# A change to a kernel

A Trainium2 kernel in raw Bass for eight cores. Each change is traced through the code before it is run; then its result is given, and at the end why.

## The inputs

From the reference program:

~~~python
D_MODEL = 1024
BATCH = 8
SEQ = 2048
DEPTH = 1
N_ATTN_HEADS = 8
HEAD_DIM = 64
D_ATTN = N_ATTN_HEADS * HEAD_DIM
D_POOL = D_MODEL - D_ATTN
POOL_WINDOWS = (2, 4, 8, 16)
N_POOL_GROUPS = len(POOL_WINDOWS)
POOL_GROUP_DIM = D_POOL // N_POOL_GROUPS
D_MIX = D_ATTN + D_POOL
D_IN_PROJ = 3 * D_ATTN + D_POOL
MOBA_BLOCK = 256
MOBA_TOPK = 3
Q_CHUNK = 128
ROPE_THETA = 10000.0
D_FF = ((8 * D_MODEL // 3 + 127) // 128) * 128
CONV_WIDTH = 3
RMS_EPS = 1e-6
NEG_INF = -1e30
kernel_name = "hybrid_moba_pool_convffn_layer"
def setup_inputs(seed: int = 0) -> dict:
    key = jax.random.key(seed)
    ks = jax.random.split(key, 16)
    f32 = jnp.float32
    def nrm(k, shape, scale):
        return jax.random.normal(k, shape, f32) * scale
    return {
        "x": nrm(ks[0], (BATCH, SEQ, D_MODEL), 1.0),
        "norm_mix_pre": 1.0 + nrm(ks[1], (DEPTH, D_MODEL), 0.05),
        "w_in": nrm(ks[2], (DEPTH, D_MODEL, D_IN_PROJ), D_MODEL ** -0.5),
        "w_pool": nrm(ks[3], (DEPTH, N_POOL_GROUPS, POOL_GROUP_DIM, POOL_GROUP_DIM), POOL_GROUP_DIM ** -0.5),
        "b_pool": nrm(ks[4], (DEPTH, D_POOL), 0.01),
        "pool_scale": 1.0 + nrm(ks[5], (DEPTH, D_POOL), 0.1),
        "w_out": nrm(ks[6], (DEPTH, D_MIX, D_MODEL), D_MIX ** -0.5),
        "norm_mix_post": 1.0 + nrm(ks[7], (DEPTH, D_MODEL), 0.05),
        "norm_ffn_pre": 1.0 + nrm(ks[8], (DEPTH, D_MODEL), 0.05),
        "w_up": nrm(ks[9], (DEPTH, D_MODEL, 2 * D_FF), D_MODEL ** -0.5),
        "conv_w": nrm(ks[10], (DEPTH, CONV_WIDTH, 1, 2 * D_FF), CONV_WIDTH ** -0.5),
        "conv_b": nrm(ks[11], (DEPTH, 2 * D_FF), 0.01),
        "w_down": nrm(ks[12], (DEPTH, D_FF, D_MODEL), D_FF ** -0.5),
        "norm_ffn_post": 1.0 + nrm(ks[13], (DEPTH, D_MODEL), 0.05),
    }
~~~

## The kernel

This version passes the check below. Parts that the changes do not touch are left out, as marked.

~~~python
import heapq
import numpy as np
from contextlib import ExitStack
import concourse.bass as bass
import concourse.mybir as mybir
from concourse.bass_utils import run_bass_kernel_spmd
from concourse.alu_op_type import AluOpType as ALU
F32 = mybir.dt.float32
BF16 = mybir.dt.bfloat16
AF = mybir.ActivationFunctionType
AX = mybir.AxisListType
S = 2048
D = 1024
NT = 16
NG = 4
H = 8
DH = 64
DFF = 2816
NPAIR = 22
NEG = -30000.0
EPS = 1e-6
SCALE = DH ** -0.5
COMPUTE = ("pe", "act", "dve", "pool")
P_ATT, P_PREP, P_SEC1, P_FFN = 0, 1000000, 2000000, 3000000
class Buf:
    def __init__(self, excl=False):
        self.w = []
        self.r = []
        self.pw = []
        self.excl = excl
        self.use = None
    def rd(self):
        return self.w + self.r if self.excl else list(self.w)
    def wr_new(self):
        deps = self.r + self.w
        self.pw = deps
        self.w = []
        self.r = []
        return list(deps)
    def wr_more(self):
        return list(self.pw)
    def all(self):
        return self.r + self.w
class Use:
    def __init__(self, cands):
        self.cands = cands
        self.ids = None
        self.ops = []
        self.left = 0
        self.b = [Buf(excl=True) for _ in cands[0]]
        for b in self.b:
            b.use = self
class Sched:
    LAT = {("act", "pe"): 0.145, ("dve", "pe"): 0.145, ("pool", "pe"): 0.145, ("pe", "act"): 0.3, ("pe", "dve"): 0.272,
# ... lines 55 to 57 left out
    SLACK = {"pool": 0.4}
    RATE = 320000.0
    CAST = 215000.0
    def __init__(self, nc, st):
        self.nc = nc
        self.st = st
        self.streams = {e: [] for e in COMPUTE + ("sp",)}
        self.sems = {e: st.enter_context(nc.semaphore("s_" + e)) for e in COMPUTE}
        self.dsem = {}
        self.ops = []
        self.order = 0
        self.base = 0
    def _collect(self, eng, rd, wr, wp, deps):
        ds = list(deps)
        for b in rd:
            ds += b.rd()
        for b in wr:
            ds += b.wr_new()
        for b in wp:
            ds += b.wr_more()
            if eng == "pe":
                ds += [h for h in b.w if "pe" in h["alts"]]
        return ds
    def _add(self, o, raw, rd, wr, wp, prio=None):
        seen = set()
# ... lines 83 to 123 left out
    def op(self, eng, fn, rd=(), wr=(), wp=(), deps=(), n=512, kind=None, slack=None):
        raw = self._collect(eng, rd, wr, wp, deps)
        alts = {eng: (fn,) + self.cost(eng, n, kind)}
        o = dict(kind="op", sig=False, seq=0, alts=alts, slack=0.15 if slack is None else slack)
        return self._add(o, raw, rd, wr, wp)
    def either(self, fns, n, kinds=None, **kw):
        o = self.op("act", None, n=n, **kw)
        o["alts"] = {e: (fns[e],) + self.cost(e, n, (kinds or {}).get(e)) for e in fns}
        return o
    def dma(self, queue, key, pairs, rd=(), wr=(), wp=(), deps=(), nbytes=524288, cast=False, prio=None):
        raw = self._collect(queue, rd, wr, wp, deps)
        if key not in self.dsem:
            self.dsem[key] = [self.st.enter_context(self.nc.semaphore("d_" + key)), 0]
        fn = lambda e: [e.dma_start(out=o_, in_=i_) for (o_, i_) in pairs]
        o = dict(kind="dma", key=key, sig=False, seq=0, slack=0.0, ndma=len(pairs), nbytes=nbytes, cast=cast,
                 alts={queue: (fn, (0.62 if queue == "pool" else 0.45) * len(pairs), 0.0)})
        return self._add(o, raw, rd, wr, wp, prio)
    def schedule(self):
# ... lines 142 to 150 left out
        wait = {e: [] for e in self.streams}
# ... lines 152 to 167 left out
        while done < len(ops):
# ... lines 169 to 227 left out
            for u in o["uses"]:
# ... lines 229 to 232 left out
                if u.left == 0:
                    for w in blocked:
                        heapq.heappush(wait["pe"], (t, w["prio"], w["idx"], w))
                    blocked = []
            for u in users[id(o)]:
                rdy = ready[id(u)]
                for ue in rdy:
# ... lines 240 to 243 left out
                    else:
                        lat = self.LAT.get((e, ue), 0.12)
                    lat += self.SLACK.get(e, 0.0) + (u["slack"] if ue == "pe" and e != "pe" else 0.0)
                    rdy[ue] = max(rdy[ue], fin + lat)
                remaining[id(u)] -= 1
# ... lines 249 to 255 left out
    def emit(self, block):
        self.schedule()
        for e, s in self.streams.items():
            for o in s:
                best = {}
                o["deps"] = []
                for d in o["raw"]:
                    if d["kind"] == "dma":
                        o["deps"].append(d)
                    elif not (d["eng"] == "pe" and e == "pe"):
                        if d["eng"] not in best or best[d["eng"]]["pos"] < d["pos"]:
                            best[d["eng"]] = d
                for d in best.values():
                    d["sig"] = True
                    o["deps"].append(d)
        keyq = {}
# ... lines 272 to 283 left out
        def make(eng):
            def body(e):
                waited = {}
                for o in self.streams[eng]:
                    need = {}
                    for d in o["deps"]:
                        k = "d_" + d["key"] if d["kind"] == "dma" else d["eng"]
                        if k not in need or need[k][1] < d["seq"]:
                            need[k] = (d["sem"], d["seq"])
# ... lines 293 to 303 left out
        block.sync(make("sp"))
        block.gpsimd(make("pool"))
        block.scalar(make("act"))
        block.vector(make("dve"))
        block.tensor(make("pe"))
LAST = {}
def build():
    nc = bass.Bass("TRN2", target_bir_lowering=False)
    def din(name, shape):
        return nc.dram_tensor(name, list(shape), F32, kind="ExternalInput").ap()
# ... lines 314 to 325 left out
    hm_d = din("hm", [128, 4])
    blk_d = din("blkind", [8, S])
    poolc_d = din("poolc", [128, 2048])
    idtri_d = din("idtri", [128, 2, 128])
    out_d = nc.dram_tensor("out", [S, D], F32, kind="ExternalOutput").ap()
    x1_d = nc.dram_tensor("x1s", [S, D], F32, kind="Internal").ap()
    with ExitStack() as st:
        MEM = st.enter_context(nc.sbuf_tensor("MEM", [128, 53184], F32))
        top = [0]
        def carve(n):
            a = top[0]
            top[0] += n
            assert top[0] <= 53184, top[0]
            return a
        def f32v(a, n):
            return MEM[:, a:a + n]
        def b16v(a, n):
            return MEM[:, a:a + n].bitcast(BF16)
        aWIN, aKT, aQT, aVA, aHY = carve(8192), carve(8192), carve(4096), carve(6144), carve(8192)
        aXS, aXN, aRP, aST, aGP, aPL, aPT = carve(4096), carve(1024), carve(4096), carve(1536), carve(1024), carve(2816), carve(2048)
        wqk = [b16v(aWIN + i * 1024, 1024).rearrange("p (c n) -> p c n", c=8) for i in range(4)]
# ... lines 347 to 351 left out
        KT = [b16v(aKT + i * 2048, 2048).rearrange("p (h n) -> p h n", h=8) for i in range(4)]
        wst = [f32v(a, 2048).rearrange("p (c n) -> p c n", c=8) for a in (aKT + 2048, aKT + 4096, aKT + 6144, aQT + 2048, aXS, aXS + 2048)]
        QT = [b16v(aQT + i * 2048, 2048).rearrange("p (h n) -> p h n", h=8) for i in range(2)]
        gbuf = [b16v(aST + i * 512 if i < 3 else (aKT + (i - 3) * 512 if i < 19 else aQT + 2048 + (i - 19) * 512), 512)
                for i in range(NPAIR)]
        VA = b16v(aVA, 4224).rearrange("p (t h n) -> p t h n", t=NT, h=H)
        yb = [b16v(aVA + 5184 + i * 256, 256).rearrange("p (q n) -> p q n", q=4) for i in range(2)]
        wd = [b16v(aVA + c * 512 if c < 12 else aWIN + (c - 12) * 512, 512) for c in range(NPAIR)]
        HY = b16v(aHY, 8192).rearrange("p (c n) -> p c n", c=8)
# ... lines 361 to 371 left out
        PT = [b16v(aPT + i * 256, 256) for i in range(8)]
        wu = [b16v(a, 1024).rearrange("p (c n) -> p c n", c=8) for a in (aPL, aPL + 1024, aQT, aQT + 1024, aPT, aPT + 1024)]
        aCS = carve(128)
        cst = b16v(aCS, 128).rearrange("p (a n) -> p a n", a=2)
# ... lines 376 to 378 left out
        rs = [sm[:, 48 + 16 * i:64 + 16 * i] for i in range(3)]
        rv = [sm[:, 96 + 16 * i:112 + 16 * i] for i in range(3)]
        mhalf = sm[:, 144:145]
        pbs = sm[:, 148:152]
        aMK = carve(192)
        mk = f32v(aMK, 192).rearrange("p (a q j) -> p a q j", a=3, q=8)
        colp = f32v(carve(8), 8)
        hm = f32v(carve(4), 4)
        ksum = f32v(carve(4), 4).rearrange("p (s j) -> p s j", s=2)
        kmD = b16v(carve(64), 64).rearrange("p (g s h j) -> p g s h j", g=2, s=2, h=4)
        rec = f32v(carve(32), 32).rearrange("p (i j) -> p i j", i=8)
        gcol = f32v(carve(8), 8)
        aGM = carve(256)
        gm = f32v(aGM, 256)
        MBT = MEM[0:64, aGM:aGM + 256].bitcast(BF16)
        aT8 = carve(256)
        top8 = f32v(aT8, 256).rearrange("p (a j) -> p a j", j=8)
        MB = b16v(carve(128), 128)
        aCW, aHL = aT8, aMK
        cwb = f32v(aCW, 176).rearrange("p (c k) -> p c k", c=44)
        halo = f32v(aHL, 88).rearrange("p (c k) -> p c k", c=44)
        corr = f32v(aHL + 88, 88).rearrange("p (c k) -> p c k", c=44)
        PS = [st.enter_context(nc.psum_tensor("ps%d" % i, [128, 1024], F32)) for i in range(4)]
        bk = [PS[i // 2][:, (i % 2) * 512:(i % 2) * 512 + 512] for i in range(8)]
        bkh = [b.bitcast(BF16) for b in bk]
        ALL8 = [(i,) for i in range(8)]
        HI4 = [(i,) for i in range(4, 8)]
        QKB, PVB = [(0,), (1,)], [(2,), (3,)]
        HIP = [(4, 5), (6, 7)]
        ALLP = [(2 * i, 2 * i + 1) for i in range(4)]
        rest = [ALL8]
        block = st.enter_context(nc.Block())
        sc = Sched(nc, st)
        op, dma = sc.op, sc.dma
        B = {}
        def buf(name):
            if name not in B:
                B[name] = Buf()
            return B[name]
        def W(first, b):
            return dict(wr=[b]) if first else dict(wp=[b])
        sc.base = P_PREP
        cstf = f32v(aT8, 256)
        op("pool", lambda e: e.memset(mhalf, -0.5), wr=[buf("mhalf")], n=1, kind="set")
        op("act", lambda e: e.activation(out=sm[:, 145:146], in_=mhalf, func=AF.Exp), rd=[buf("mhalf")], wr=[buf("tl")], n=1)
        ones = float(np.array([0x3F803F80], np.uint32).view(np.float32)[0])
        def va_ones(half, deps=()):
            op("dve", lambda e: e.memset(MEM[:, aVA + 2112 * half:aVA + 2112 * half + 2112].rearrange(
                "p (a n) -> p a n", n=33)[:, :, 32:33], ones), wr=[buf("VAones%d" % half)], deps=deps, n=64)
        va_ones(0)
        op("dve", lambda e: e.memset(kmD, 0.0), wr=[buf("kmD")], n=128)
        def load_x(tt, deps=()):
            s = tt % 4
            dma("sp", "fx%d" % s, [(xs[s], x_d[tt * 128:(tt + 1) * 128, :])], wr=[buf("xs%d" % s)], deps=deps)
        def load_rope(G, deps=()):
            s = G % 2
            dma("sp", "rp%d" % s, [(rpt[s], rope_d[G])], wr=[buf("rp%d" % s)], deps=deps)
        xsrc = {}
        for tt in range(NT):
            xsrc[tt] = (xs[tt % 4], buf("xs%d" % (tt % 4)))
        for i in range(3):
            xsrc[4 + i] = (f32v(aVA + 2112 + 1024 * i, 1024), buf("x%d" % (4 + i)))
        xsrc[7] = (f32v(aGP, 1024), buf("x7"))
        def first_x(tt, deps=()):
            return dma("sp", "xf%d" % tt, [(xsrc[tt][0], x_d[tt * 128:(tt + 1) * 128, :])], wr=[xsrc[tt][1]], deps=deps)
        WCH = [("qk", i) for i in (0, 2, 1, 3)] + [("vu", i) for i in range(4)]
        wslot = [0, 1, 2, 3, 4, 5, 0, 1]
        wst_al = {}
        def load_w(n):
            kind, i = WCH[n]
            src = w_qk_d[i] if kind == "qk" else w_vu_d[i]
            k = wslot[n]
            dma("sp", "ws%d" % k, [(wst[k], src)], wr=[buf("ws%d" % k)], deps=wst_al.get(n, ()), nbytes=1048576)
        def cast_w(n):
            kind, i = WCH[n]
            st_, sb = wst[wslot[n]], buf("ws%d" % wslot[n])
            for c in range(8):
                dst = wqk[i][:, c, :] if kind == "qk" else wvu[i // 2][:, c, (i % 2) * 256:(i % 2) * 256 + 256]
                db = buf("wqk%d" % i) if kind == "qk" else buf("wvu%d" % i)
                first = c == 0
                sc.either(dict(
                    dve=lambda e, c=c, dst=dst: e.tensor_scalar(out=dst, in0=st_[:, c, :], scalar1=gcol[:, c:c + 1],
                                                                scalar2=None, op0=ALU.mult),
                    act=lambda e, c=c, dst=dst: e.activation(out=dst, in_=st_[:, c, :], func=AF.Copy,
                                                             scale=gcol[:, c:c + 1])),
                    256, dict(dve="x2", act="sb"), rd=[sb, buf("gcol")], **W(first, db))
        for tt in range(4):
            first_x(tt)
            if tt == 0:
                dma("sp", "cst", [(cstf, idtri_d.rearrange("p a n -> p (a n)"))], wr=[buf("top8")], nbytes=131072)
        op("dve", lambda e: e.tensor_copy(out=MEM[:, aCS:aCS + 128].bitcast(BF16), in_=cstf), rd=[buf("top8")], wr=[buf("cst")],
           n=256)
        dma("sp", "c0", [(gcol, gcol_d)], wr=[buf("gcol")], nbytes=4096)
        load_w(0)
        load_w(1)
        dma("sp", "rp0", [(rpt[0], rope_d[0])], wr=[buf("rp0")])
        dma("sp", "c1", [(colp, colp_d), (hm, hm_d)], wr=[buf("c1")], nbytes=8000)
        for n in range(2, 4):
            load_w(n)
        def rsqrt(i, tt):
            v, y, s = rv[i][:, tt:tt + 1], rs[i][:, tt:tt + 1], sq[i][:, tt:tt + 1]
            op("pool", lambda e: e.tensor_scalar(out=v, in0=s, scalar1=1.0 / D, scalar2=EPS, op0=ALU.mult, op1=ALU.add),
               rd=[buf("sq%d_%d" % (i, tt))], wr=[buf("rv%d_%d" % (i, tt))], kind="one")
            op("pool", lambda e: e.tensor_tensor(out=y, in0=v, in1=mhalf, op=ALU.pow),
               rd=[buf("rv%d_%d" % (i, tt)), buf("mhalf")], wr=[buf("rs%d_%d" % (i, tt))], kind="pow")
            return buf("rs%d_%d" % (i, tt))
        hT_b = [buf("hT%d" % t) for t in range(NT)]
        yT_b = [buf("yT%d" % g) for g in range(NG)]
# ... lines 487 to 489 left out
        def prep_norm(tt):
            xa, xab = xsrc[tt]
            xi = tt if tt < 4 else tt % 2
            xb = buf("xn%d" % xi)
            op("act", lambda e: e.activation(out=xn[xi], in_=xa, func=AF.Square, accum_out=sq[0][:, tt:tt + 1]),
               rd=[xab], wr=[xb, buf("sq0_%d" % tt)], n=1024, kind="acc")
            rb = rsqrt(0, tt)
            sc.either(dict(
                dve=lambda e: e.tensor_scalar(out=xn[xi], in0=xa, scalar1=rs[0][:, tt:tt + 1], scalar2=None, op0=ALU.mult),
                act=lambda e: e.activation(out=xn[xi], in_=xa, func=AF.Copy, scale=rs[0][:, tt:tt + 1])),
                1024, dict(dve="x2", act="sb"), rd=[xab, rb], wr=[xb])
            return lambda: transposes(tt, xb, hT_b[tt], xi, 0.0 if tt < 4 else 0.8)
        def transposes(tt, xb, dst_b, xi, slack):
            u = Use(rest[0])
            for c in range(8):
                tr = op("pe", lambda e, c=c: e.transpose(out=bkh[u.ids[0]][:, c * 128:(c + 1) * 128],
                                                    in_=xn[xi][:, c * 128:(c + 1) * 128], identity=ident),
                   rd=[xb, buf("cst")], n=128, slack=slack, **W(c == 0, u.b[0]))
            def src():
                return bkh[u.ids[0]].rearrange("p (c n) -> p c n", c=8)
            dst = HY[:, :, tt * 128:(tt + 1) * 128]
            sc.either(dict(act=lambda e: e.copy(out=dst, in_=src()), dve=lambda e: e.tensor_copy(out=dst, in_=src())),
                      1024, dict(dve="x2"), rd=u.b, wr=[dst_b])
            return tr
        def qk_unit(G, kind, hg):
            wi = (0 if kind == "k" else 2) + hg
            bb = [Use(rest[0]), Use(rest[0])]
            for s in range(2):
                for c in range(8):
                    op("pe", lambda e, c=c, s=s: e.matmul(bk[bb[s].ids[0]], lhsT=wqk[wi][:, c, s * 128:(s + 1) * 128],
                                                          rhs=HY[:, c, G * 512:(G + 1) * 512], start=(c == 0), stop=(c == 7)),
                       rd=[buf("wqk%d" % wi)] + hT_b[4 * G:4 * G + 4], **W(c == 0, bb[s].b[0]))
            rb = buf("rp%d" % (G % 2))
            t_b = [buf("rt%d" % i) for i in range(4)]
            for i, (s, a) in enumerate(((0, 0), (0, 1), (1, 1), (1, 0))):
                op("dve", lambda e, i=i, s=s, a=a: e.tensor_tensor(out=rtmp[i], in0=bk[bb[s].ids[0]], in1=rpt[G % 2][:, a, :],
                                                                  op=ALU.mult),
                   rd=[bb[s].b[0], rb], wr=[t_b[i]])
            k_ = nstg[0] % 3
            nstg[0] += 1
            sb_ = [buf("stg%d_%d" % (k_, s)) for s in range(2)]
            op("pool", lambda e: e.tensor_tensor(out=stg[k_][0], in0=rtmp[0], in1=rtmp[2], op=ALU.subtract),
               rd=[t_b[0], t_b[2]], wr=[sb_[0]])
            op("pool", lambda e: e.tensor_tensor(out=stg[k_][1], in0=rtmp[3], in1=rtmp[1], op=ALU.add),
               rd=[t_b[1], t_b[3]], wr=[sb_[1]])
            if kind == "k":
                dst, db = KT[G], buf("KT%d_%d" % (G, hg))
                alias = buf("ws%d" % (G - 1)).all() if G else []
            else:
                dst, db = QT[G % 2], buf("QT%d_%d" % (G % 2, hg))
                alias = buf("ws3").all() if G == 1 else []
            for s in range(2):
                dma("pool" if G == 0 else "sp", "sg%d%d_%d" % (G == 0, k_, s), [(dst[32 * s:32 * s + 32, 4 * hg:4 * hg + 4, :], stg[k_][s])],
                    rd=[sb_[s]], deps=alias, nbytes=131072, **W(s == 0, db))
            if kind == "k":
                for s in range(2):
# ... lines 546 to 548 left out
                    op("dve", lambda e, s=s: e.tensor_tensor(
                        out=kmD[:, hg, s, :, 2 * G:2 * G + 2], in0=ksum[:, s, :].unsqueeze(1).to_broadcast([128, 4, 2]),
                        in1=hm.unsqueeze(2).to_broadcast([128, 4, 2]), op=ALU.mult),
                       rd=[buf("ksum%d" % s), buf("c1")], wp=[buf("kmD")], n=8)
            return k_
        def gating(G, ks):
            u = Use(rest[0])
            def g_v():
                return bk[u.ids[0]][:, 0:256]
            def mT():
                return bkh[u.ids[0]][0:64, 512:1024]
            first = [True]
            for i in range(4):
                for hg in range(2):
                    for s in range(2):
                        op("pe", lambda e, i=i, hg=hg, s=s: e.matmul(
                            g_v()[:, i * 64 + hg * 32:i * 64 + hg * 32 + 32], lhsT=stg[ks[hg]][s][:, i * 128:(i + 1) * 128],
                            rhs=kmD[:, hg, s, :, :].rearrange("p h j -> p (h j)"), start=(s == 0), stop=(s == 1)),
                           rd=[buf("stg%d_%d" % (ks[hg], s)), buf("kmD")], n=64, **W(first[0], u.b[0]))
                        first[0] = False
            def tab(a):
                return mk[:, a, 2 * G:2 * G + 2, :].unsqueeze(2).to_broadcast([128, 2, 16, 8])
            def v4(ap):
                return ap.rearrange("p (q r j) -> p q r j", q=2, r=16)
# ... lines 573 to 578 left out
            gm3 = gm.rearrange("p (a j) -> p a j", j=8)
            op("dve", lambda e: e.tensor_tensor(out=gm3, in0=gm3, in1=top8[:, :, 2:3].to_broadcast([128, 32, 8]), op=ALU.is_ge),
               rd=[tpb], wr=[gmb], n=256)
            op("dve", lambda e: e.tensor_tensor(out=v4(gm), in0=v4(gm), in1=tab(1), op=ALU.mult), rd=[buf("mk")], wr=[gmb], n=256)
            for q in range(2):
                op("dve", lambda e, q=q: e.tensor_tensor(
                    out=MB[:, q * 128:(q + 1) * 128].rearrange("p (i j h) -> p i h j", i=2, h=8),
                    in0=gm[:, q * 128:(q + 1) * 128].rearrange("p (i h j) -> p i h j", i=2, h=8),
                    in1=mk[:, 2, 2 * G + q, :].unsqueeze(1).unsqueeze(1).to_broadcast([128, 2, 8, 8]), op=ALU.add),
                   rd=[gmb, buf("mk")], n=800, **W(q == 0, buf("MB")))
            for i in range(4):
                op("pe", lambda e, i=i: e.transpose(out=mT()[:, i * 128:(i + 1) * 128], in_=MB[:, i * 64:(i + 1) * 64],
                                                    identity=ident),
                   rd=[buf("MB"), buf("cst")], n=128, **W(i == 0, u.b[0]))
            op("dve", lambda e: e.tensor_copy(out=MBT, in_=mT()), rd=u.b, wr=[gmb])
            dma("sp", "mbt", [(QT[G % 2][64:72, :, :], MBT)], rd=[gmb],
                wr=[buf("QTm%d" % (G % 2))], nbytes=60000)
        def vu1(tt, s):
            u = Use(rest[0])
            nh = 2 if tt < 4 else 1
            for hf in range(nh):
                ca, cb = (hf * 256, hf * 256 + 256) if nh == 2 else (0, 512)
                for c in range(8):
                    op("pe", lambda e, c=c, ca=ca, cb=cb: e.matmul(
                        bk[u.ids[0]][:, ca:cb], lhsT=HY[:, c, tt * 128:(tt + 1) * 128], rhs=wvu[s][:, c, ca:cb],
                        start=(c == 0), stop=(c == 7)),
                       rd=[buf("wvu%d" % (2 * s + q)) for q in range(2) if ca < 256 * q + 256 and cb > 256 * q] + [hT_b[tt]],
                       n=cb - ca, **W(hf == 0 and c == 0, u.b[0]))
            if s == 0:
                dst = VA[:, tt, :, 0:64]
                def src():
                    return bk[u.ids[0]].rearrange("p (h n) -> p h n", h=H)
                sc.either(dict(act=lambda e: e.copy(out=dst, in_=src()), dve=lambda e: e.tensor_copy(out=dst, in_=src())),
                          512, rd=u.b, wr=[VA_b[tt]])
            else:
                dst = uring[:, tt % 5, :]
                sc.either(dict(act=lambda e: e.copy(out=dst, in_=bk[u.ids[0]]),
                               dve=lambda e: e.tensor_copy(out=dst, in_=bk[u.ids[0]])),
                          512, rd=u.b, wr=[buf("ur%d" % (tt % 5))])
        op("pool", lambda e: e.tensor_tensor(out=pbs, in0=colp[:, 0:4], in1=colp[:, 4:8], op=ALU.mult), rd=[buf("c1")],
           wr=[buf("pbs")], kind="one")
        def pool_mix(G):
            for g in range(4):
                b = [Use(rest[0]), Use(rest[0])]
                for i in range(4):
                    tt = 4 * G + i
                    op("pe", lambda e, g=g, i=i, tt=tt, b=b: e.matmul(
                        bk[b[0].ids[0]][:, i * 128:(i + 1) * 128], lhsT=uring[:, tt % 5, g * 128:(g + 1) * 128],
                        rhs=poolA[:, 2 if tt == 0 else 0, g, :], start=True, stop=(tt == 0)),
                       rd=[buf("ur%d" % (tt % 5)), buf("poolc")], n=128, **W(i == 0, b[0].b[0]))
                    if tt > 0:
                        op("pe", lambda e, g=g, i=i, tt=tt, b=b: e.matmul(
                            bk[b[0].ids[0]][:, i * 128:(i + 1) * 128], lhsT=uring[:, (tt - 1) % 5, g * 128:(g + 1) * 128],
                            rhs=poolA[:, 1, g, :], start=False, stop=True),
                           rd=[buf("ur%d" % ((tt - 1) % 5)), buf("poolc")], wp=[b[0].b[0]], n=128)
                df = diffs[g % 2]
                op("act", lambda e, df=df, b=b: e.copy(out=df, in_=bk[b[0].ids[0]]), rd=[b[0].b[0]], wr=[buf("df%d" % (g % 2))])
                op("pe", lambda e, g=g, df=df, b=b: e.matmul(bk[b[1].ids[0]], lhsT=wpool[:, g, :], rhs=df, start=True, stop=True),
                   rd=[buf("df%d" % (g % 2)), buf("poolc")], wr=[b[1].b[0]])
                dst = HY[:, 4 + g, G * 512:(G + 1) * 512]
                sc.either(dict(
                    dve=lambda e, g=g, b=b, dst=dst: e.tensor_scalar(
                        out=dst, in0=bk[b[1].ids[0]], scalar1=colp[:, g:g + 1], scalar2=colp[:, 4 + g:5 + g],
                        op0=ALU.add, op1=ALU.mult),
                    act=lambda e, g=g, b=b, dst=dst: e.activation(
                        out=dst, in_=bk[b[1].ids[0]], func=AF.Identity, scale=colp[:, 4 + g:5 + g], bias=pbs[:, g:g + 1])),
                    512, dict(act="ptr", dve="ptr"), rd=[b[1].b[0], buf("c1"), buf("pbs")], wp=[yT_b[G]])
        def attn(G):
            nkt = 4 * G + 4
            nr = 64 if G < 2 else 72
            its = [(h, kt) for h in range(H) for kt in range(nkt)]
            N = len(its)
            qu = [Use(QKB) for _ in its]
            pu = [Use(PVB) for _ in range(H)]
            def qk(n):
                h, kt = its[n]
                nd = kt - 4 * G
                c0 = max(0, nd) * 128
                u = qu[n]
                op("pe", lambda e: e.matmul(bk[u.ids[0]][:, c0:512], lhsT=KT[kt // 4][0:nr, h, (kt % 4) * 128:(kt % 4) * 128 + 128],
                                            rhs=QT[G % 2][0:nr, h, c0:512], start=True, stop=(nd < 0)),
                   rd=[buf("KT%d_%d" % (kt // 4, h // 4)), buf("QT%d_%d" % (G % 2, h // 4))] + (
                       [buf("QTm%d" % (G % 2)), buf("KTind%d" % (kt // 4))] if G > 1 else []), wr=u.b, n=512 - c0)
                if nd >= 0:
                    op("pe", lambda e: e.matmul(bk[u.ids[0]][:, c0:c0 + 128], lhsT=ident, rhs=tri, start=False, stop=True),
                       rd=[buf("cst")], wp=u.b, n=128)
            qk(0)
            qk(1)
            for n in range(N):
                h, kt = its[n]
                c0 = max(0, kt - 4 * G) * 128
                u, pb, p = qu[n], pu[h], n % 8
                op("act", lambda e, c0=c0, u=u, p=p: e.activation(out=PT[p][:, c0:512], in_=bk[u.ids[0]][:, c0:512], func=AF.Exp,
                                                                  scale=SCALE),
                   rd=u.b, wr=[buf("PT%d" % p)], n=512 - c0)
                for qb in range(c0 // 128, 4):
                    op("pe", lambda e, h=h, kt=kt, qb=qb, p=p, pb=pb: e.matmul(
                        bk[pb.ids[0]][:, qb * 65:qb * 65 + 65], lhsT=PT[p][:, qb * 128:qb * 128 + 128], rhs=VA[:, kt, h, 0:65],
                        start=(kt == 0 and qb == 0), stop=(kt == nkt - 1)),
                       rd=[buf("PT%d" % p), VA_b[kt], buf("VAones%d" % (kt // 8))], n=128, **W(kt == 0 and qb == 0, pb.b[0]))
                if n + 2 < N:
                    qk(n + 2)
                if kt == nkt - 1:
                    r, k = h % 2, (h // 2) % 2
                    rcb, ybb = buf("rec%d" % r), buf("yb%d" % k)
                    def pv(pb=pb):
                        return bk[pb.ids[0]][:, 0:260].rearrange("p (q n) -> p q n", q=4)
                    op("dve", lambda e, r=r, pv=pv: e.reciprocal(out=rec[:, r, :], in_=pv()[:, :, 64]),
                       rd=[pb.b[0]], wr=[rcb], n=4, kind="x8")
                    op("dve", lambda e, r=r, k=k, pv=pv: e.tensor_tensor(
                        out=yb[k][:, :, 64 * r:64 * r + 64], in0=pv()[:, :, 0:64],
                        in1=rec[:, r, :].unsqueeze(2).to_broadcast([128, 4, 64]), op=ALU.mult),
                       rd=[pb.b[0], rcb], n=256, **W(r == 0, ybb))
                    if r == 1:
                        tu = Use(HI4)
                        for qb in range(4):
                            op("pe", lambda e, qb=qb, k=k, tu=tu: e.transpose(
                                out=bkh[tu.ids[0]][:, qb * 128:qb * 128 + 128], in_=yb[k][:, qb, :], identity=ident),
                               rd=[ybb, buf("cst")], n=128, slack=0.3, **W(qb == 0, tu.b[0]))
                        dst = HY[:, h // 2, G * 512:(G + 1) * 512]
                        def src(tu=tu):
                            return bkh[tu.ids[0]][:, 0:512]
                        sc.either(dict(act=lambda e, dst=dst, src=src: e.copy(out=dst, in_=src()),
                                       dve=lambda e, dst=dst, src=src: e.tensor_copy(out=dst, in_=src())),
                                  512, dict(dve="x2"), rd=tu.b, wp=[yT_b[G]])
        x1w = [None] * NT
        bulk = []
        def ps(u):
            return PS[u.ids[0] // 2]
        last_sec = []
        def sec1(tt):
            G, s, u = tt // 4, tt % 4, Use(HIP if tt < 12 else ALLP)
            load_x(tt)
            for dh in range(2):
                for c in range(8):
                    mm = op("pe", lambda e, c=c, dh=dh: e.matmul(
                        ps(u)[:, dh * 512:(dh + 1) * 512], lhsT=HY[:, c, tt * 128:(tt + 1) * 128],
                        rhs=w_out_sb[:, c, dh * 512:(dh + 1) * 512], start=(c == 0), stop=(c == 7)),
# ... lines 717 to 722 left out
            op("dve", lambda e: e.scalar_tensor_tensor(out=n1a[tt % 2], in0=ps(u)[:, :], scalar=rs[1][:, tt:tt + 1], in1=g_post,
                                                       op0=ALU.mult, op1=ALU.mult),
               rd=u.b + [rb, buf("g12")], wr=[nb], n=1024)
            op("pool", lambda e: e.tensor_tensor(out=xs[s], in0=n1a[tt % 2], in1=xs[s], op=ALU.add),
               rd=[nb], wr=[xsb], n=1024)
            x1w[tt] = dma("sp", "x1w%d" % s, [(x1_d[tt * 128:(tt + 1) * 128, :], xs[s])], rd=[xsb])
# ... lines 729 to 739 left out
        def load_wu(n):
            s = n % 6
            dma("pool", "wu%d" % s, [(wu[s], w_up_d[n % NPAIR])], wr=[buf("wu%d" % s)], deps=wu_alias[s] if n < 6 else (),
                nbytes=1048576, cast=True)
        def up_section(g, alias_tA, alias_g, extra=None):
            prev = [None]
            halo_al = union(["mk"])
            unit = []
            for p in range(NPAIR):
                first = None
                n = g * NPAIR + p
                ws = n % 6
                for half in range(2):
                    u = 2 * n + half
# ... lines 754 to 756 left out
                    for c in range(8):
                        for tb in range(2):
                            mm = op("pe", lambda e, c=c, half=half, pr=pr, ws=ws, tb=tb: e.matmul(
                                bk[pr.ids[tb]], lhsT=wu[ws][:, c, half * 128:(half + 1) * 128],
                                rhs=HY[:, c, g * 1024 + tb * 512:g * 1024 + tb * 512 + 512],
                                start=(c == 0), stop=(c == 7)),
                               rd=[buf("wu%d" % ws)] + hT2_b[8 * g + 4 * tb:8 * g + 4 * tb + 4],
                               deps=unit + (last_exp if 4 <= u < 8 else []) if c == tb == 0 else (),
                               **W(c == 0, pr.b[tb]))
# ... lines 766 to 789 left out
                def fin(n=n, p=p):
                    tg, tv = (2 * n) % 4, (2 * n + 1) % 4
                    op("act", lambda e: e.activation(out=tA[tg], in_=tA[tg], func=AF.Silu), rd=[tA_b[tg]], wr=[tA_b[tg]],
                       deps=last_exp if n < 4 else (), n=1024, kind="sb")
                    op("pool", lambda e: e.tensor_tensor(out=gbuf[p], in0=tA[tg], in1=tA[tv], op=ALU.mult),
                       rd=[tA_b[tg], tA_b[tv]], wr=[g_b[p]], deps=alias_g(p) if g == 0 else (), n=1024)
                if prev[0] is not None:
# ... lines 797 to 802 left out
        def last_tile(p, s):
            nb = [buf("n1b%d" % (i + 2)) for i in range(2)]
            for i in range(2):
                nb[i].r = buf("n1b%d" % i).all()
            n1, acc = n1b[1], [sq[1][:, 0:1], sq[1][:, 1:2]]
            part = rv[1][:, 0:1]
            for hf in range(2):
                cs = slice(hf * 512, hf * 512 + 512)
                op("act", lambda e, cs=cs, hf=hf: e.activation(out=n1b[0][:, cs], in_=ps(p)[:, cs], func=AF.Square,
                                                               accum_out=acc[hf]),
                   rd=[p.b[hf]], wr=[buf("sqx%d" % hf)], deps=buf("n1b0").all(), n=512, kind="acc")
                op("dve", lambda e, cs=cs: e.tensor_tensor(out=n1[:, cs], in0=ps(p)[:, cs], in1=g_fpost[:, cs], op=ALU.mult),
                   rd=[p.b[hf], buf("g3")], wr=[nb[hf]], deps=buf("n1b1").all(), n=512)
            op("pool", lambda e: e.tensor_scalar(out=part, in0=acc[0], scalar1=1.0 / D, scalar2=EPS, op0=ALU.mult, op1=ALU.add),
               rd=[buf("sqx0")], wr=[buf("part")], kind="one")
            op("pool", lambda e: e.tensor_scalar(out=rv[1][:, 1:2], in0=acc[1], scalar1=1.0 / D, scalar2=part, op0=ALU.mult,
                                                 op1=ALU.add), rd=[buf("sqx1"), buf("part")], wr=[buf("rvx")], kind="one")
            op("pool", lambda e: e.tensor_tensor(out=rs[1][:, 0:1], in0=rv[1][:, 1:2], in1=mhalf, op=ALU.pow),
               rd=[buf("rvx"), buf("mhalf")], wr=[buf("rsx")], kind="pow")
            for hf in range(2):
                cs = slice(hf * 512, hf * 512 + 512)
                fb = buf("fin%d" % hf)
                op("dve", lambda e, cs=cs: e.scalar_tensor_tensor(out=xs[s][:, cs], in0=n1[:, cs], scalar=rs[1][:, 0:1],
                                                                  in1=xs[s][:, cs], op0=ALU.mult, op1=ALU.add),
                   rd=[nb[hf], buf("rsx"), buf("xs%d" % s)], wr=[fb], n=512)
                outs.append(dma("sp", "of%d" % hf, [(out_d[(NT - 1) * 128:NT * 128, cs], xs[s][:, cs])], rd=[fb], nbytes=262144))
        def down(g):
            for i in range(8):
# ... lines 831 to 836 left out
                for dh, c in order:
                    op("pe", lambda e, c=c, dh=dh, i=i, p=p: e.matmul(
                        bk[p.ids[dh]], lhsT=gbuf[c][:, i * 128:(i + 1) * 128], rhs=wd[c][:, dh * 512:(dh + 1) * 512],
                        start=(c == 0), stop=(c == NPAIR - 1)),
                       rd=[g_b[c], buf("wd%d" % c)], **W(c == 0, p.b[dh]))
# ... lines 842 to 855 left out
        def union(names):
            return sum([buf(n).all() for n in names], [])
        def norms(G):
            sc.base = P_PREP
            late = [prep_norm(tt) for tt in range(4 * G, 4 * G + 4)] if G == 0 else []
            for f in late:
                f()
            for tt in range(4 * G, 4 * G + 4) if G else ():
                prep_norm(tt)()
        def qk_all(G):
            ks = []
            for kind, hg in (("k", 0), ("q", 0), ("k", 1), ("q", 1)):
                k_ = qk_unit(G, kind, hg)
                if kind == "q":
                    ks.append(k_)
            return ks
        def next_x(G):
            for tt in range(4 * G, 4 * G + 4):
                load_x(tt, bulk)
            load_rope(G, bulk)
        def vu(G, s):
            for tt in range(4 * G, 4 * G + 4):
                vu1(tt, s)
            if s == 1:
                yT_b[G].pw = sum([hT_b[4 * G + i].all() for i in range(4)], [])
        def prep(G):
            norms(G)
            ks = qk_all(G)
            gating(G, ks)
            vu(G, 0)
            vu(G, 1)
            if G < 3:
                next_x(G + 1)
            pool_mix(G)
        norms(0)
        for i in range(2):
            wst_al[4 + i] = union(["xs%d" % (2 * i), "xs%d" % (2 * i + 1)])
        for n in range(4):
            cast_w(n)
            load_w(n + 4)
        last_w = list(buf("ws1").pw)
        for tt in range(4, 8):
            first_x(tt, last_w)
        x7 = xsrc[7][1].w[-1]
        bulk.append(x7)
        dma("sp", "rp1", [(rpt[1], rope_d[1])], wr=[buf("rp1")], deps=last_w)
        dma("sp", "mk", [(mk, mk_d)], wr=[buf("mk")], deps=last_w, nbytes=100000)
        qk_all(0)
        dma("pool", "c2", [(b16v(aPL, 1024), poolc_d)], wr=[buf("poolc")], deps=[xsrc[5][1].w[-1]], nbytes=1048576, cast=True)
        for n in range(4, 8):
            cast_w(n)
        for i in range(4):
            buf("xs%d" % i).r = buf("ws%d" % (4 + i // 2)).all()
        rest[0] = HI4
        vu(0, 0)
        vu(0, 1)
        rest[0] = ALL8
        norms(1)
        rest[0] = HI4
        xal = sum([xsrc[i][1].all() for i in (4, 5, 6)], [])
        for t in range(8, NT):
            VA_b[t].r = list(xal)
        gp_al = xsrc[7][1].all()
        va_ones(1, xal)
        for i in range(8):
            buf("PT%d" % i).r = union(["xn2", "xn3"])
        for i in range(2):
            buf("yb%d" % i).r = list(xal)
        qk_all(1)
        for g in range(4):
            dma("pool", "blk%d" % g, [(KT[g][64:72, :, :], blk_d[:, g * 512:(g + 1) * 512].unsqueeze(1).to_broadcast([8, H, 512]))],
                wr=[buf("KTind%d" % g)], deps=(buf("ws%d" % (g - 1)).all() if g else []) + [buf("QT1_1").w[-1]], nbytes=65536, cast=True)
        sc.base = P_ATT
        attn(0)
        sc.base = P_PREP
        vu(1, 0)
        pool_mix(0)
        vu(1, 1)
        next_x(2)
        pool_mix(1)
        sc.base = P_ATT
        attn(1)
        prep(2)
        prep(3)
        sc.base = P_SEC1
        w_al = union(["wvu%d" % i for i in range(4)])
        w_out_v = w_out_d.rearrange("(c p) n -> p c n", p=128)
        for i in range(2):
            dma("pool", "wout%d" % i, [(w_out_sb[:, :, i * 512:(i + 1) * 512], w_out_v[:, :, i * 512:(i + 1) * 512])],
                wr=[buf("w_out%d" % i)], deps=union(["wqk%d" % i for i in range(4)]), nbytes=2097152, cast=True)
        dma("sp", "g12", [(g_post, gains_d[0]), (g_fpre, gains_d[1])], wr=[buf("g12")], deps=w_al, nbytes=1048576)
        dma("sp", "cwb", [(cwb, cwb_d)], wr=[buf("cwb")], deps=union(["top8"]), nbytes=90000)
        for i in range(2):
            buf("n1a%d" % i).r = list(w_al)
        sc.base = P_ATT
        attn(2)
        sc.base = P_SEC1
        for tt in range(8):
            sec1(tt)
        sc.base = P_ATT
        attn(3)
        dma("sp", "g3", [(g_fpost, gains_d[2])], wr=[buf("g3")], deps=gp_al)
        wu_alias[0] = union(["poolc"])
        wu_alias[1] = union(["ur%d" % i for i in range(5)])
        q_al = [union(["QT%d_0" % s, "QT%d_1" % s, "QTm%d" % s]) for s in range(2)]
        st_al = union(["stg%d_%d" % (i, j) for i in range(3) for j in range(2)])
        last_exp = union(["PT%d" % i for i in range(8)])
        pt_al = last_exp
        wu_alias[2] = wu_alias[3] = q_al[0]
        wu_alias[4] = wu_alias[5] = pt_al
        sc.base = P_SEC1
        for tt in range(8, 12):
            sec1(tt)
        sc.base = P_FFN
        for n in range(6):
            load_wu(n)
        va_al = union(["VA%d" % t for t in range(NT)] + ["VAones0", "VAones1", "yb0", "yb1"])
        w_down_v = w_down_d.rearrange("(c p) n -> p c n", p=128)
        rp_al = union(["rp0", "rp1"] + ["rt%d" % i for i in range(4)])
        k_al = union(["KT%d_%d" % (g, h) for g in range(NG) for h in range(2)] + ["KTind%d" % g for g in range(NG)])
        def alias_g(p):
            return st_al if p < 3 else (k_al if p < 19 else q_al[1])
        def load_wd(c, dep=()):
            al = va_al if c < 12 else union(["w_out0", "w_out1", "g12"])
            dma("pool", "wd%d" % c, [(wd[c], w_down_v[:, c, :])], wr=[buf("wd%d" % c)], deps=al + list(dep), cast=True)
        def late(p):
            if p in (2, 4, 6, 8):
                sec1(11 + p // 2)
        up_section(0, rp_al, alias_g, late)
        n1_alias = ()
        for i in range(2):
            buf("n1b%d" % i).r = buf("n1a%d" % i).all()
        hb, cb_ = buf("halo"), buf("corr")
        op("pool", lambda e: e.tensor_tensor(out=corr[:, :, 0], in0=halo[:, :, 1], in1=cwb[:, :, 1], op=ALU.mult),
           rd=[hb, buf("cwb")], wr=[cb_], n=44)
        op("pool", lambda e: e.tensor_tensor(out=corr[:, :, 1], in0=halo[:, :, 1], in1=cwb[:, :, 0], op=ALU.mult),
           rd=[hb, buf("cwb")], wp=[cb_], n=44)
        op("pool", lambda e: e.tensor_tensor(out=halo[:, :, 0], in0=halo[:, :, 0], in1=cwb[:, :, 0], op=ALU.mult),
           rd=[buf("cwb")], wr=[hb], n=44)
        op("pool", lambda e: e.tensor_tensor(out=corr[:, :, 0], in0=corr[:, :, 0], in1=halo[:, :, 0], op=ALU.add),
           rd=[hb], wr=[cb_], n=44)
        down(0)
        up_section(1, (), None)
        down(1)
        op("sp", lambda e: e.nop(), deps=outs)
        sc.emit(block)
        LAST["sched"] = sc
    return nc
def host_prep(inputs):
# ... lines 1005 to 1039 left out
    hm = (np.arange(128)[:, None] % 4 == np.arange(4)[None, :]).astype(f)
    blk = np.zeros((8, S), f)
    for j in range(8):
        blk[j, j * 256:(j + 1) * 256] = 1.0
    poolA = np.zeros((3, 4, 128, 128), f)
    tp = np.arange(128)[:, None]
# ... lines 1046 to 1058 left out
    return dict(
        w_qk=c(w_qk), w_vu=c(w_vu), w_out=c(inputs["w_out"][0]), w_up_r=c(w_up_r), w_down=c(inputs["w_down"][0]),
        gains=c(gains), gcol=c(gcol), colp=c(colp), cwb=c(cwb), rope=c(rope), mk=c(mk), hm=c(hm),
        blkind=c(blk), poolc=c(poolc), idtri=c(idtri))
_NC_CACHE = {}
def kernel(**inputs):
    shared = host_prep(inputs)
    x = np.asarray(inputs["x"], np.float32)
    if "nc" not in _NC_CACHE:
        _NC_CACHE["nc"] = build()
    nc = _NC_CACHE["nc"]
    in_maps = [dict(shared, x=np.ascontiguousarray(x[b])) for b in range(8)]
    res = run_bass_kernel_spmd(nc, in_maps, core_ids=list(range(8)))
    return np.stack([r["out"] for r in res.results], axis=0).astype(np.float32)
~~~

## The check

Each version is built for the chip and then run in the instruction-level simulator with its race detector on. The run must end, and the outputs must be finite and agree with the reference within bounds. A version can fail by a data race, a semaphore race, a deadlock, NaN or inf, wrong values, a read of memory that it has not written, or a refusal by the build. The simulator fills memory that was never written with NaN and refuses most reads of bytes that still belong to an earlier tile. The race detector takes semaphore waits and drains, with what follows from them, as order. Queue order serves between TensorE's matmuls and transposes, except in the row-tile case below; on another engine it does not order a compute instruction's write after an earlier compute instruction's read, whatever the distance. It also counts as data races, when nothing orders them, two engines on one PSUM bank and 32-partition quadrant, reads included; two matmuls from different row tiles of one tiling mode into one bank and quadrant; and two Pool instructions in which different Q7 cores both read or both write the same 16 partitions, the cores being counted from each operand's start partition. A wait on an engine's compute instruction covers its earlier compute instructions. Most reads of SBUF or PSUM bytes last written under another tensor's name are refused, padding included.

## Change 1, to the kernel above

~~~diff
--- before.py
+++ after.py
@@ -421,6 +421,10 @@
         cstf = f32v(aT8, 256)
         op("pool", lambda e: e.memset(mhalf, -0.5), wr=[buf("mhalf")], n=1, kind="set")
         op("act", lambda e: e.activation(out=sm[:, 145:146], in_=mhalf, func=AF.Exp), rd=[buf("mhalf")], wr=[buf("tl")], n=1)
+        def zero_rows(a, name, deps=()):
+            op("pool", lambda e: e.memset(MEM[64:72, a:a + 2048], 0.0), wr=[buf(name)], deps=deps, n=2048, kind="set")
+        zero_rows(aQT, "QTm0")
+        zero_rows(aKT, "KTind0")
         ones = float(np.array([0x3F803F80], np.uint32).view(np.float32)[0])
         def va_ones(half, deps=()):
             op("dve", lambda e: e.memset(MEM[:, aVA + 2112 * half:aVA + 2112 * half + 2112].rearrange(
@@ -645,7 +649,6 @@
                     512, dict(act="ptr", dve="ptr"), rd=[b[1].b[0], buf("c1"), buf("pbs")], wp=[yT_b[G]])
         def attn(G):
             nkt = 4 * G + 4
-            nr = 64 if G < 2 else 72
             its = [(h, kt) for h in range(H) for kt in range(nkt)]
             N = len(its)
             qu = [Use(QKB) for _ in its]
@@ -655,10 +658,10 @@
                 nd = kt - 4 * G
                 c0 = max(0, nd) * 128
                 u = qu[n]
-                op("pe", lambda e: e.matmul(bk[u.ids[0]][:, c0:512], lhsT=KT[kt // 4][0:nr, h, (kt % 4) * 128:(kt % 4) * 128 + 128],
-                                            rhs=QT[G % 2][0:nr, h, c0:512], start=True, stop=(nd < 0)),
-                   rd=[buf("KT%d_%d" % (kt // 4, h // 4)), buf("QT%d_%d" % (G % 2, h // 4))] + (
-                       [buf("QTm%d" % (G % 2)), buf("KTind%d" % (kt // 4))] if G > 1 else []), wr=u.b, n=512 - c0)
+                op("pe", lambda e: e.matmul(bk[u.ids[0]][:, c0:512], lhsT=KT[kt // 4][0:72, h, (kt % 4) * 128:(kt % 4) * 128 + 128],
+                                            rhs=QT[G % 2][0:72, h, c0:512], start=True, stop=(nd < 0)),
+                   rd=[buf("KT%d_%d" % (kt // 4, h // 4)), buf("QT%d_%d" % (G % 2, h // 4)),
+                       buf("QTm%d" % (G % 2)), buf("KTind%d" % (kt // 4))], wr=u.b, n=512 - c0)
                 if nd >= 0:
                     op("pe", lambda e: e.matmul(bk[u.ids[0]][:, c0:c0 + 128], lhsT=ident, rhs=tri, start=False, stop=True),
                        rd=[buf("cst")], wp=u.b, n=128)
@@ -917,14 +920,13 @@
             VA_b[t].r = list(xal)
         gp_al = xsrc[7][1].all()
         va_ones(1, xal)
+        zero_rows(aKT + 2048, "KTind1", buf("ws0").all())
+        zero_rows(aQT + 2048, "QTm1", buf("ws3").all())
         for i in range(8):
             buf("PT%d" % i).r = union(["xn2", "xn3"])
         for i in range(2):
             buf("yb%d" % i).r = list(xal)
         qk_all(1)
-        for g in range(4):
-            dma("pool", "blk%d" % g, [(KT[g][64:72, :, :], blk_d[:, g * 512:(g + 1) * 512].unsqueeze(1).to_broadcast([8, H, 512]))],
-                wr=[buf("KTind%d" % g)], deps=(buf("ws%d" % (g - 1)).all() if g else []) + [buf("QT1_1").w[-1]], nbytes=65536, cast=True)
         sc.base = P_ATT
         attn(0)
         sc.base = P_PREP
@@ -935,6 +937,10 @@
         pool_mix(1)
         sc.base = P_ATT
         attn(1)
+        sc.base = P_PREP
+        for g in range(4):
+            dma("pool", "blk%d" % g, [(KT[g][64:72, :, :], blk_d[:, g * 512:(g + 1) * 512].unsqueeze(1).to_broadcast([8, H, 512]))],
+                wr=[buf("KTind%d" % g)], deps=buf("ws%d" % (g - 1)).all() if g > 1 else (), nbytes=65536, cast=True)
         prep(2)
         prep(3)
         sc.base = P_SEC1
~~~

### Trace

1. The hunks in order.
- Hunk 1 adds `zero_rows`, a Pool `memset` of `MEM[64:72, a:a + 2048]` to 0.0, and calls it for `aQT` (buf `QTm0`) and `aKT` (buf `KTind0`).
- Hunk 2 removes `nr`.
- Hunk 3 makes every QK matmul contract rows `0:72` and read `QTm(G%2)` and `KTind(kt//4)` for all G. The PSUM uses are unchanged.
- Hunk 4 adds `zero_rows(aKT + 2048, "KTind1", ws0.all())` and `zero_rows(aQT + 2048, "QTm1", ws3.all())`, and removes the `blk` DMA loop at that place.
- Hunk 5 puts the `blk` loop after `attn(1)` under `P_PREP`, with deps `ws(g-1).all()` only for g > 1 and without `QT1_1.w[-1]`. Semaphores `d_blk0..3` keep their keys.

2. Addresses and legality. In fp32 words `aWIN`=0, `aKT`=8192, `aQT`=16384, `aVA`=20480. `KT[g]` covers `aKT + 2048g` for 2048 words, `QT[i]` likewise. The four memsets cover partitions 64..71 of words 16384..18432 (QT[0]), 8192..10240 (KT[0]), 10240..12288 (KT[1]) and 18432..20480 (QT[1]): exactly rows 64:72 of all 8 heads. The operand is SBUF, fp32, starts at partition 64, and fp32 zero reads as two bf16 zeros. All views belong to `MEM`, so the name is right. No space is carved.

3. Values for G = 0 and 1. In `attn(0)` kt runs 0..3: KT[0] and QT[0]. In `attn(1)` kt runs 0..7: KT[0], KT[1], QT[1]. Rows 64..71 are zero on both sides, adding 0·0 to each score. Could stale data be read instead? Each matmul lists `QTm` and `KTind` in `rd`, and `rd()` returns the memset from `w`. For G = 2 and 3 the old `nr` was already 72.

4. Does a memset clash with the weight staging? `wst[0]` is `aKT + 2048`, used by `load_w(0)` and `load_w(6)` (`wslot[6]`=0); `wst[3]` is `aQT + 2048`, used by `load_w(3)`. Hunk 4 stands after `for n in range(4, 8): cast_w(n)`. So `ws0.all()` holds the load of chunk 6 and its eight casts; that load had `wr_new` over the casts of chunk 0. `ws3.all()` holds load 3 and its casts. KT[0] and QT[0] appear in no `wst` entry. Both staged slots are drained before they are zeroed.

5. The moved `blk` DMAs, trip by trip.
- g=0: `wr_new` on `KTind0` gives the memset and the matmuls of `attn(0)` (32) and of `attn(1)` with kt 0..3.
- g=1: the memset (itself behind `ws0.all()`) and the `attn(1)` matmuls with kt 4..7. That chain replaces the dropped `ws0` dep.
- g=2, 3: `ws1.all()` (load 7 and casts) and `ws2.all()`, as before. The dropped `QT1_1` dep concerned another region and only delayed the transfer.
`emit` keeps the latest PE dependency and sets `sig`. `attn(2)` is traced later, so its `rd` sees the DMA. The lines of `_add` that record readers are left out.

6. The `mbt` DMA writes `QT[G % 2][64:72]` with `wr=[QTm]`. In `prep(2)` it now waits for the `QTm0` memset and the `attn(0)` matmuls, in `prep(3)` for `attn(1)`'s. Is there a cycle? Through their buffers `attn(0)` and `attn(1)` depend on nothing from `prep(2)`, the `blk` DMAs or `mbt`, so the buffer graph stays acyclic. `d_mbt` is shared by two DMAs, ordered through `gmb` as before. Later aliases `k_al` and `q_al` include `KTind` and `QTm`, whose writers chain back to the memsets.

7. Neighbours on Pool. The check counts two Pool instructions in which different Q7 cores both write the same 16 partitions, the cores counted from each operand's start partition. The Trainium skill, GPSIMD Engine Reference, states that consecutive Pool instructions are no barrier between cores and that a wait on the completion semaphore is needed. A memset starting at partition 64 with 8 partitions is counted as core 0 writing partitions 64..71, inside the group 64..79. A full-height Pool instruction writes 64..79 with core 4. These are different cores writing the same 16 partitions; the rule as worded does not ask for the same bytes.

8. Is there such a pair without a wait? The first Pool op is `memset(mhalf, -0.5)`; `mhalf = sm[:, 144:145]` must be 128 partitions, since it pairs with `rv` for 128-row tiles. It has no deps. `zero_rows(aQT, "QTm0")` follows with `deps=()` and `wr=[QTm0]`, a fresh buf with empty `r` and `w`, so `raw` is empty. `emit` builds waits from `o["raw"]` alone, hence no wait stands between the two. Between compute instructions of one engine the race detector grants queue order only to TensorE's matmuls and transposes. Core 4 of the first and core 0 of the second write group 64..79 unordered.

9. Could another order close it? `schedule` is partly left out, so the stream order is not fixed here. All three early memsets are ready at time zero with no deps; whichever order is chosen, `mhalf` and a `zero_rows` memset are separated by no wait, unless a waiting Pool op falls between them that covers the earlier one. The first such op in `rsqrt` waits on ACT's Square, which waits on the x load and not on Pool by any printed dependency; the `pow` waits on `mhalf` but is itself full-height. The two `zero_rows` memsets do not clash with each other: both are core 0.

10. The other side of the first memsets. The next Pool op, the first `tensor_scalar(out=v, ...)` in `rsqrt`, writes 128 partitions with a dep only on its `sq0_tt`; nothing makes it wait for the zeroing. The memsets of hunk 4 wait on ACT/DVE casts and a DMA, and sit among the rope ops `tensor_tensor(out=stg[k_][0], ...)`, whose shape is left out. In the printed passing code the Pool compute ops all start at partition 0, and its only partition-64 accesses on that queue are DMAs; these memsets are the first offset Pool compute.

11. Weighing. Values, coverage of the read rows, byte-level ordering and liveness all close (steps 3 to 6), and no build rule is broken by step 2. The open finding is the Q7 pair of steps 7 to 10: Pool writes from start partition 64 beside full-height Pool writes with no semaphore between. It is met in the first few Pool instructions and does not depend on data. If the detector applied that rule only to overlapping bytes, the version would pass, with the `KTind1` memset over `wst[0]` as the riskiest access, closed by `buf("ws0").all()`. On the rule as worded, the forecast is a data race between `memset(mhalf)` and the first `zero_rows`.

Verdict before the run: it fails with a data race (chance of passing: 40 in 100).

### Result

The version failed with a data race.

~~~text
RaceCondition: Serialization hazard (Pool instruction with Q7 core 4 writing SBUF partitions 64-79 then Pool instruction with Q7 core 0 writing SBUF partitions 64-79): the earlier instruction is Pool instruction #5 and engine Pool is only synchronized with Pool instructions through #4 when the current instruction issues; two Q7 cores both reading, or both writing, the same 16 SBUF partitions at the same time can corrupt data and hang the Pool engine (seen on trn2 hardware). Make the Pool engine wait for the earlier instruction's completion before it issues the current one.
Earlier instruction:
I-368 :  PL Memset out=[dt.float32@MEM_set+51728:[[53184, 128], [1, 1]]] mode=Const constant=3204448256  update:S[s_pool]++1
Current instruction:
I-369 :  PL Memset out=[dt.float32@MEM_set+3420160:[[53184, 8], [1, 2048]]] mode=Const constant=0  update:S[s_pool]++1
~~~

## Trying a fix

Step 8 found it: instruction #5 is `memset(mhalf, -0.5)`, core 4 on partitions 64-79; the current one is a `zero_rows` memset, core 0 there, with Pool synchronized only through #4. One helper serves all four offset memsets; moving it to `dve` removes every such pair, including step 10's.

~~~diff
--- before.py
+++ after.py
@@ -423,5 +423,5 @@
         op("act", lambda e: e.activation(out=sm[:, 145:146], in_=mhalf, func=AF.Exp), rd=[buf("mhalf")], wr=[buf("tl")], n=1)
         def zero_rows(a, name, deps=()):
-            op("pool", lambda e: e.memset(MEM[64:72, a:a + 2048], 0.0), wr=[buf(name)], deps=deps, n=2048, kind="set")
+            op("dve", lambda e: e.memset(MEM[64:72, a:a + 2048], 0.0), wr=[buf(name)], deps=deps, n=2048)
         zero_rows(aQT, "QTm0")
         zero_rows(aKT, "KTind0")
~~~

With the four memsets on `dve`, the printed Pool compute has no start-64 operand left, and the buffers still order the zeroing before matmuls, `mbt` and `blk` DMAs. `va_ones` already uses a `dve` memset without `kind`, so that call form is proven. The risk is a fault that the first race hid, likely in the changed schedule or the moved `blk` loop; the traced dependencies there look complete, so passing is favoured. Chance of passing: 85 in 100.

The patched version passed the check.

The run confirms the cure in the simulator; the patched version was not run on a chip. The patch removes the conflict itself, since Q7 cores no longer do the zeroing. The change's design stays; the four memsets take places in the `dve` stream instead. The run does not single out the two later call sites, which share the patched line, and the moved `blk` loop passed only as part of the whole.

## Why change 1 failed

The deciding rule comes from the check: two Q7 cores, counted from each operand's start partition, may not both write the same 16 partitions without a wait or an explicit drain between the two instructions, even at different bytes. Before the change no printed Pool compute instruction sliced a later start partition, so, as far as the printed lines show, the same core served each group. The message reports corruption and hangs seen on trn2; this kernel was not run on a chip.

The trace in hindsight. Steps 7 and 8 decided it, and they hold.

The result settles step 11's doubt: the rule needs no shared bytes. It confirms the 128 partitions of `mhalf`, which step 8 inferred with `sm` left out, and that no wait stood between the two memsets in the order that step 9 left open, with `schedule` partly unseen. Steps 5 and 6 rested on left-out lines of `_add` and `gating`, step 10 on the unseen shape of `stg`.

Step 9 passed over ACT's queue: the `Exp` into `sm[:, 145:146]` reads `mhalf`, so a wait on a Square that follows it on ACT would also cover the `mhalf` memset. The message shows no such wait between the pair, so the finding stands. Step 10's further pairings went unreported; in the patched version the zeroing is no longer Pool work, so they cannot arise from it.

To carry over. When a change adds a Pool compute instruction whose operand starts at a partition such as 64, count Q7 cores from each operand's start partition and check that a semaphore wait or a drain orders it against each Pool instruction, before or after it, in which another core reads 16 partitions that it reads, or writes 16 partitions that it writes. Buffer-level dependencies need not give such a wait when the bytes are disjoint.
